# A change to a kernel

A Trainium2 kernel in raw Bass. Each change is traced through the code before it is run; then its result is given, and at the end why.

## The inputs

From the reference program:

~~~python
D_MODEL = 1024
BATCH = 1
SEQ = 1024
DEPTH = 1
GRID_W = 64
CTX_LEN = 256
N_HEADS = 8
N_KV_HEADS = 2
HEAD_DIM = 64
GROUP = N_HEADS // N_KV_HEADS
ATTN_W = N_HEADS * HEAD_DIM
KV_W = N_KV_HEADS * HEAD_DIM
WINDOW = 128
BLOCK = 128
HYENA_W = D_MODEL // 2
HYENA_ORDER = 2
FILTER_BANDS = 16
FILTER_EMB = 1 + 2 * FILTER_BANDS
FILTER_HIDDEN = 64
DECAY_TARGET = 1e-2
FAST_DECAY_PCT = 0.3
SLOW_DECAY_PCT = 1.5
ROPE_BASE = 10000.0
AXIS_ROT = HEAD_DIM // 2
N_EXPERTS = 16
EC_CAPACITY = 2
D_FF = 2048
N_BRANCHES = 2
EPS = 1e-6
NEG = -1e30
OFF_Q = 3 * HYENA_W
OFF_K = OFF_Q + ATTN_W
OFF_V = OFF_K + KV_W
OFF_G = OFF_V + KV_W
IN_W = OFF_G + N_BRANCHES * D_MODEL
kernel_name = 'hybrid_hyena_swa_ec_dit_layer'
~~~

The reference program's inputs, by name, type and shape:

~~~text
x: float32 [1, 1024, 1024]
c: float32 [1, 1024]
ctx: float32 [1, 256, 1024]
c_ctx: float32 [1024]
ada_w: float32 [1, 1024, 6144]
ada_b: float32 [1, 6144]
norm1: float32 [1, 1024]
norm2: float32 [1, 1024]
w_in: float32 [1, 1024, 4352]
conv_w: float32 [1, 3, 1536]
conv_b: float32 [1, 1536]
filt_w1: float32 [1, 33, 64]
filt_b1: float32 [1, 64]
filt_w2: float32 [1, 64, 64]
filt_b2: float32 [1, 64]
filt_w3: float32 [1, 64, 64]
filt_b3: float32 [1, 64]
filt_freq: float32 [1, 64]
filt_out: float32 [1, 64, 2048]
hyena_bias: float32 [1, 2, 512]
q_norm: float32 [1, 64]
k_norm: float32 [1, 64]
attn_sink: float32 [1, 8]
w_branch_a: float32 [1, 512, 1024]
w_branch_b: float32 [1, 512, 1024]
w_out: float32 [1, 1024, 1024]
router: float32 [1, 1024, 16]
w_gate: float32 [1, 16, 1024, 2048]
w_up: float32 [1, 16, 1024, 2048]
w_down: float32 [1, 16, 2048, 1024]
~~~

## The kernel

This version passes the check below. Parts that the changes do not touch are left out, as marked.

~~~python
from contextlib import ExitStack
import numpy as np
import concourse.bass as bass
from concourse import mybir
P = 128
D = 1024
L = 1024
LC = 256
KD = D // P
NT = L // P
NTC = LC // P
NTA = NT + NTC
LA = L + LC
HY = 512
NCH = HY // P
HC = HY // 2
ORD = 2
LQ = L // 4
FC = LQ // P
NH = 8
# ... lines 21 to 56 left out
TABLES = 10
# ... lines 58 to 116 left out
def build(nc, A, out):
    root = ExitStack()
    with root:
        taken = []
        def sem(name):
            taken.append(nc.alloc_semaphore(name=name))
            return taken[-1]
# ... lines 124 to 127 left out
        def scope(stack):
            def sb(name, shape, dt=F32):
                return stack.enter_context(nc.sbuf_tensor(name, shape, dt))
            def ps(name, shape, dt=F32):
                return stack.enter_context(nc.psum_tensor(name, shape, dt))
            return sb, ps
        g = {"nc": nc, "sem": sem, "scope": scope, "A": A, "out": out}
        sb, _ = scope(root)
# ... lines 136 to 150 left out
        g["hid"] = right.enter_context(nc.sbuf_tensor("hid", [H2, L // 2], F32, side="right"))
        with ExitStack() as s12:
            sb12, _ = scope(s12)
            g["qkv"] = sb12("qkv", [P, NTA, QKV])
            g["sil"] = sb12("sil", [P, 2, KD])
            with ExitStack() as s:
                sbh, _ = scope(s)
# ... lines 158 to 170 left out
                with ExitStack() as below:
                    sbw, _ = scope(below)
                    g["hf"] = sbw("hf", [P, 3, 512])
                    g["rows1"], g["rows2"] = sbw("rows1", [80, P]), sbw("rows2", [56, P])
                with ExitStack() as below:
                    sbw, _ = scope(below)
# ... lines 177 to 179 left out
                with ExitStack() as below:
                    sbw, _ = scope(below)
# ... lines 182 to 188 left out
                right.enter_context(nc.sbuf_tensor("dft_pad", [P, 8], F32, side="right"))
                with ExitStack() as below:
                    g["tf_lo"] = below.enter_context(nc.sbuf_tensor("dft_lo", [P, TABLES, FC, LQ], F32R, side="right"))
                with ExitStack() as below:
                    g["ti"] = below.enter_context(nc.sbuf_tensor("idft_in", [P, 8, FC, LQ], F32, side="right"))
                g["tf"] = right.enter_context(nc.sbuf_tensor("dft_in", [P, TABLES, FC, LQ], F32, side="right"))
# ... lines 195 to 201 left out
        with ExitStack() as s:
            sby, _ = scope(s)
            with ExitStack() as below:
                sbw, _ = scope(below)
                g["wo_hi"], g["wo_lo"] = (sbw(n, [P, KD, D], F32R) for n in ("wo_hi", "wo_lo"))
            with ExitStack() as below:
                sbw, _ = scope(below)
                g["ya_r"], g["yb_r"], g["wa_lo"], g["wb_lo"] = (sbw(n, [P, NCH, D], F32R)
                                                                for n in ("ya_parts", "yb_parts", "w_a_lo", "w_b_lo"))
            with ExitStack() as below:
                sbw, _ = scope(below)
                sbw("pm_first_pad", [P, 96])
                g["pm_first"] = sbw("pm_first", [P, NT, 2, HC])
            with ExitStack() as below:
                sbw, _ = scope(below)
# ... lines 217 to 219 left out
            with ExitStack() as below:
                sbw, _ = scope(below)
# ... lines 222 to 239 left out
        with ExitStack() as s:
            sbe, _ = scope(s)
# ... lines 242 to 244 left out
            with nc.Block() as block:
                @block.sync
                def _(sp):
# ... lines 248 to 257 left out
                def _(pe):
# ... lines 259 to 268 left out
                def _(act):
# ... lines 270 to 279 left out
                def _(pool):
# ... lines 281 to 286 left out
                def _(dve):
# ... lines 288 to 296 left out
def three(pe, out, a_hi, a_lo, b_hi, b_lo, start, stop):
    pe.matmul(out, a_hi, b_hi, start=start, stop=False)
    pe.matmul(out, a_hi, b_lo, start=False, stop=False)
    return pe.matmul(out, a_lo, b_hi, start=False, stop=stop)
def front(g):
    nc, sem, A = g["nc"], g["sem"], g["A"]
# ... lines 303 to 314 left out
    first, last = {}, {}
    for i, (u, _, _) in enumerate(groups):
        first.setdefault(u, i)
        last[u] = i + 1
# ... lines 319 to 323 left out
    with ExitStack() as s:
        sb, ps = g["scope"](s)
# ... lines 326 to 335 left out
        with ExitStack() as below:
            sbb, _ = g["scope"](below)
# ... lines 338 to 360 left out
        w2, w3 = (g["g2row"][0:H2, 512 + H2 * i:512 + H2 * i + H2] for i in range(2))
# ... lines 362 to 366 left out
        hid = g["hid"]
# ... lines 368 to 388 left out
        w_first = [[sem(f"w_first{u}_{half}") for half in range(2)] for u in range(2)]
        w_hi_ready, w_lo_ready = sem("w_hi_ready"), sem("w_lo_ready")
        w_hi_first, w_lo_first = ([sem(f"w_{part}_first{u}") for u in range(2)] for part in ("hi", "lo"))
# ... lines 392 to 397 left out
        turned, part_hi, part_lo = sem("turned_early"), sem("turned_hi"), sem("turned_lo")
# ... lines 399 to 425 left out
        with nc.Block() as block:
            @block.sync
            def _(sp):
# ... lines 429 to 503 left out
            def _(pool):
# ... lines 505 to 534 left out
            def _(act):
# ... lines 536 to 542 left out
                def first_high(u, q):
                    act.wait_ge(w_first[u][q // 2], 16)
                    k = slice(2 * q, 2 * q + 2)
                    act.activation(w_hi[u][:, k], w[:, u, k], ACT.Copy).then_inc(w_hi_first[u], 1)
                def high_part(u):
                    act.wait_ge(w_in[u % 2], 16 * (u // 2))
                    act.wait_ge(group_done, last[u - 2])
                    act.activation(w_hi[u % 2][:], w[:, u % 2], ACT.Copy).then_inc(w_hi_ready, 1)
                def evacuate(i):
# ... lines 552 to 554 left out
                    if i < FIRST:
                        act.activation(qkv[:, c, 0:2 * UW], src, ACT.Copy).then_inc(evacuated, 1)
                    elif u < QKV_UNITS:
                        act.activation(qkv[:, c, UW * u:UW * u + UW], src[:, 0:UW], ACT.Copy).then_inc(evacuated, 1)
                    elif u < QKV_UNITS + HY_UNITS:
# ... lines 560 to 564 left out
                        act.activation(ub[:, 1 + 512 * h:513 + 512 * h], src, ACT.Copy).then_inc(evacuated, 1)
# ... lines 566 to 578 left out
                def turned_high(job):
                    act.wait_ge(turned, job + 1)
# ... lines 581 to 621 left out
                def high_tokens(i):
# ... lines 623 to 625 left out
                    act.activation(h_hi[:, k, a:a + n], hf[:, i % 3, :n], ACT.Copy).then_inc(hi_ready, 1)
# ... lines 627 to 679 left out
            def _(dve):
# ... lines 681 to 764 left out
                def low_part(i):
# ... lines 766 to 768 left out
                    dve.tensor_tensor(h_lo[:, k, a:a + n], hf[:, i % 3, :n], h_hi[:, k, a:a + n].bitcast(F32),
                                      ALU.subtract).then_inc(lo_ready, 1)
# ... lines 771 to 957 left out
            def _(pe):
# ... lines 959 to 964 left out
                def turn_early(job):
# ... lines 966 to 976 left out
                    mm.then_inc(turned, 1)
# ... lines 978 to 1111 left out
                for i in range(EARLY, len(groups)):
                    project(i)
                    if i == EARLY + 2:
                        pe.wait_ge(sin_ready, 1)
                        pe.matmul(p_f[:], w2, hid[:], start=True, stop=True).then_inc(fz_ready, 1)
# ... lines 1117 to 1131 left out
def attention(g):
    nc, sem, A = g["nc"], g["sem"], g["A"]
# ... lines 1134 to 1136 left out
    with ExitStack() as s:
        sb, ps = g["scope"](s)
# ... lines 1139 to 1154 left out
        tf, tf_lo = g["tf"], g["tf_lo"]
# ... lines 1156 to 1187 left out
        def attention_sync(sp):
            for part in range(2):
                sp.dma_start(sel[NH * part:NH * part + NH].rearrange("m j c -> m (j c)"), A["sel"]).then_inc(small_in, 16)
# ... lines 1191 to 1208 left out
        def output_copy(act, n):
# ... lines 1210 to 1212 left out
            act.activation(o_raw[:], values_bank(n)[:], ACT.Copy).then_inc(o_copied, 1)
        def attention_scalar(act):
# ... lines 1215 to 1222 left out
            def context_copy(u):
# ... lines 1224 to 1228 left out
                act.activation(pT[n % 2][kv][:, 3:5, j, :], p_c[:, 0:LC].rearrange("p (c t) -> p c t", t=P), ACT.Copy)\
# ... lines 1230 to 1233 left out
            def high_table(m):
# ... lines 1235 to 1237 left out
                act.activation(tf_hi[:, m], tf[:, m], ACT.Copy).then_inc(table_high, 1)
            for u in range(U):
                n, h = divmod(u, NH)
                a = first_column(n)
                if u == 2:
                    act.wait_ge(small_in, 32)
                    act.activation(sel_r[:], sel[:], ACT.Copy).then_inc(sel_ready, 1)
# ... lines 1245 to 1261 left out
        def denominators(dve, n):
# ... lines 1263 to 1270 left out
            high = r_parts[:, n % 2, 0:NH]
            dve.tensor_copy(high, r[:, n % 2]).then_inc(r_step, 1)
            dve.wait_ge(r_step, 4 * n + 3)
            dve.tensor_tensor(r_parts[:, n % 2, NH:2 * NH], r[:, n % 2], high.bitcast(F32), ALU.subtract).then_inc(r_step, 1)
# ... lines 1275 to 1285 left out
        def attention_vector(dve):
            def q_low(n, bank):
                dve.wait_ge(qk_hi, n)
                for kv in range(NKV):
                    ins = dve.tensor_tensor(qS[n][rows(1 - kv), kv].rearrange("p j t -> p (j t)"), bank[rows(kv), :],
                                            qS[n][rows(kv), kv].rearrange("p j t -> p (j t)").bitcast(F32),
                                            ALU.subtract)
# ... lines 1293 to 1310 left out
            def sink_difference(n):
# ... lines 1312 to 1314 left out
                dve.tensor_tensor(es0[:, n % 2], nm[:, NH * n:NH * n + NH], sinks[:].rearrange("p j k -> p (j k)"),
                                  ALU.subtract).then_inc(es0_ready, 1)
            def low_table(m):
                dve.wait_ge(table_high, m + 1)
                dve.tensor_tensor(tf_lo[:, m], tf[:, m], tf_hi[:, m].bitcast(F32), ALU.subtract).then_inc(table_low, 1)
# ... lines 1320 to 1339 left out
        def values(pe, n, part):
            b = blocks(n)
            tiles = [(i, t) for i, t in enumerate(b)] + [(3, NT), (4, NT + 1)]
            if part >= len(tiles):
                return
            if part == 0:
# ... lines 1346 to 1349 left out
            i, t = tiles[part]
            for kv in range(NKV):
                v = HD * (NG + kv)
                mm = pe.matmul(values_bank(n)[HD * kv:HD * kv + HD, :], qkv[:, t, v:v + HD],
                               pT[n % 2][kv][:, i].rearrange("p j t -> p (j t)"),
                               start=part == 0, stop=part == len(tiles) - 1)
            if part == len(tiles) - 1:
# ... lines 1357 to 1371 left out
        def attention_tensor(pe):
# ... lines 1373 to 1376 left out
            def fill(count):
                for _ in range(count):
# ... lines 1379 to 1436 left out
def hyena(g, right, filters):
    with right, ExitStack() as outer:
        sbo, _ = g["scope"](outer)
        sbo("kspec_pad", [P, 96])
        with ExitStack() as below:
            sbb, _ = g["scope"](below)
            sbb("kspec_first", [P, FC, 2, 4, HC])
            g["pm_hi"] = sbb("pm_hi", [P, 2 * ORD - 1, NT, 2, HC], F32R)
        KS = sbo("kspec", [P, 2 * ORD, FC, 2, 4, HC])
        with ExitStack() as below:
            g["tf_again"] = g["scope"](below)[0]("dft_again", [P, 8, FC, LQ])
# ... lines 1448 to 1453 left out
        mm = pe.matmul(out, table[:, h, P * c:P * c + P], x[:, h], start=first and h == 0, stop=last and h == FC - 1)
    return mm
def split_class_sum(pe, out, hi, lo, x_hi, x_lo, c, first=True, last=True):
    for h in range(FC):
        at = slice(P * c, P * c + P)
        mm = three(pe, out, hi[:, h, at], lo[:, h, at], x_hi[:, h], x_lo[:, h], first and h == 0, last and h == FC - 1)
    return mm
def spectra(g, KS):
    nc, sem, A = g["nc"], g["sem"], g["A"]
    hid, fpm, decay, ya = g["hid"], g["fpm"], g["decay"], g["ya"]
    tf_hi, tf_lo = g["tf_hi"], g["tf_lo"]
    SETS = 2 * ORD
    with ExitStack() as s:
        sb, ps = g["scope"](s)
        with ExitStack() as below:
            pm_lo = g["scope"](below)[0]("pm_lo", [P, 2, NT, 2, HC], F32R)
# ... lines 1470 to 1490 left out
        n_done = {j: n + 1 for n, j in enumerate(jobs)}
        n_freed = {j: n + 1 for n, j in enumerate(frees)}
# ... lines 1493 to 1518 left out
        def spectra_tensor(pe):
            def filters(i, halves=range(2)):
                o, ch = i // 2, HC * (i % 2)
                for q in halves:
# ... lines 1523 to 1525 left out
                    for h in range(FC):
                        at = 2 * P * q + P * h
                        for half_, j in enumerate(two):
                            rows = slice(FH * half_, FH * half_ + FH)
# ... lines 1530 to 1533 left out
            def spectrum(i, c, odd):
# ... lines 1535 to 1537 left out
                def add(out, table, x, first=True, last=True):
                    return split_class_sum(pe, out, tf_hi[:, table], tf_lo[:, table], x[0], x[1], c, first, last)
# ... lines 1540 to 1562 left out
            for part in range(2):
                values(pe, NT - 1, part)
            turn_r(pe, NT - 1)
            spread(pe, NT - 2)
            for part in range(2, 5):
                values(pe, NT - 1, part)
# ... lines 1569 to 1595 left out
        def spectra_scalar(act):
            def high_part(i, n):
                q = Q[n]
                act.wait_ge(pm_whole, 4 * i + n + 1)
                act.activation(high_at(i)[:, FC * q:FC * q + FC], pm_at(i)[:, FC * q:FC * q + FC], ACT.Copy)\
                   .then_inc(pm_high, 1)
            def even_copy(i, c):
# ... lines 1603 to 1606 left out
                act.activation(cp[:, k % 2].rearrange("p z n -> p (z n)"), pj[:, pair[j], 0], ACT.Copy).then_inc(cp_ready, 1)
# ... lines 1608 to 1626 left out
        def spectra_vector(dve):
# ... lines 1628 to 1648 left out
            def low_part(i, n):
                tiles = slice(FC * Q[n], FC * Q[n] + FC)
                dve.wait_ge(pm_high, 4 * i + n + 1)
                dve.tensor_tensor(pm_lo_at(i)[:, tiles], pm_at(i)[:, tiles], high_at(i)[:, tiles].bitcast(F32),
                                  ALU.subtract).then_inc(pm_ready, 1)
# ... lines 1654 to 1659 left out
            def even(i, c):
# ... lines 1661 to 1666 left out
                dve.tensor_tensor(half[:, k % 2, 1], cp[:, k % 2], other, ALU.subtract).then_inc(freed, 1)
            def both(i, c):
# ... lines 1669 to 1675 left out
                dve.tensor_tensor(k4[:, 1], half[:, k % 2], odd, ALU.subtract).then_inc(freed, 1)
# ... lines 1677 to 1711 left out
def convolve(g, KS):
    nc, sem, A = g["nc"], g["sem"], g["A"]
# ... lines 1714 to 1716 left out
    with ExitStack() as s:
        sb, ps = g["scope"](s)
        sb("dft_again_space", [P, 8, FC, LQ])
        ut = sb("ut", [P, 2, 2, 2, FC, HC])
        cp, cp_other = sb("cp", [P, 2, 4 * HC]), g["gate_rows"]
        wa = sb("wave_a", [P, 2, 4, HC])
# ... lines 1723 to 1730 stand in the diff
        p_b = ps("p_branch", [P, 512])
        acc = ps("p_acc", [P, 2, 4, LQ])
        gate_in, ti_in = sem("gate_in"), sem("ti_in")
# ... lines 1734 to 1739 stand in the diff
        gated = sem("gated")
        g["merge_in"] = sem("merge_in")
        spectrum_done, spectrum_read, v_in, tf_in, ks_ready = g["spectra_sems"]
        S_LAST = 8 * SETS
        through_banks = [("turn", 0), ("forward", 0), ("forward", 1), ("turn", 1), ("forward", 2), ("forward", 3),
                         ("turn", 2), ("forward", 4), ("forward", 5), ("turn", 3), ("forward", 6), ("forward", 7)]
        def first_bank(kind, i):
            return 4 * through_banks.index((kind, i))
        def convolve_sync(sp):
            def load_columns(j):
                if j >= 2:
                    sp.wait_ge(branch_done, j - 1)
                sp.dma_start(w2[:, j % 2], A["w_branch_b"][0][:, P * j:P * j + P].rearrange("(c p) n -> p c n", p=P))\
                  .then_inc(w2_in[j % 2], 16)
            def load_gate(i):
                if i:
                    sp.wait_ge(gated, 2 * i)
                else:
                    sp.wait_ge(emptied, first_bank("forward", 1) + 4)
                at = HY * (i // 2 + 1) + HC * (i % 2)
                sp.dma_start(gate[:], g["z_dram"][at:at + HC, :].rearrange("(c p) t -> p c t", p=P)).then_inc(gate_in, 16)
            def load_merge_input(i, tile, src):
                sp.wait_ge(spec_ready, 2 * FC * (i + 1))
                sp.dma_start(tile, src.rearrange("(c p) n -> p c n", p=P)).then_inc(g["merge_in"], 16)
            sp.wait_ge(spectrum_done, S_LAST)
            load_columns(0)
            for i in range(2):
                sp.wait_ge(g["y_stored"][i], 32 * (NT // 2))
            sp.dma_start(y2[:], g["yb_dram"][:, 0:512].rearrange("(c p) t -> p c t", p=P)).then_inc(y2_in, 16)
            load_columns(1)
# ... lines 1770 to 1786 stand in the diff
                pe.wait_ge(ti_in, 16)
            if c == 0 and i:
                pe.wait_ge(gated, 2 * i)
            for sign, terms in enumerate((((0, 0), (1, 0), (1, 1), (2, 1)), ((0, 1), (2, 0), (3, 0), (3, 1)))):
                pe.wait_ge(spec_ready, 2 * k + sign + 1)
                for j in range(2):
                    for q, z in terms:
                        mm = pe.matmul(acc[:, j, q, :], spec[:, k % 2, sign, q % 2, z, P * j:P * j + P],
                                       ti[:, 2 * q + z, c, :], start=c == 0 and (q, z) in ((0, 0), (2, 1)),
                                       stop=c == FC - 1 and (q, z) in ((0, 1), (3, 1)))
                    if sign:
                        mm.then_inc(b_done, 1)
# ... lines 1799 to 1819 left out
        def turned_half(act, i, par):
            for q2 in range(2):
                n = first_bank("turn", i) + 2 * par + q2
                act.wait_ge(filled, n + 1)
                act.activation(values_at(i)[:, par, q2].rearrange("p h n -> p (h n)"), pj[:, n % BANKS], ACT.Copy)\
                   .then_inc(emptied, 1)
        g["turn_half"], g["turned_half"] = turn_half, turned_half
        def convolve_tensor(pe):
# ... lines 1828 to 1832 left out
            def forward(k):
                i, c = divmod(k, FC)
                for odd in range(2):
                    for bank in range(2):
                        n = first_bank("forward", k) + 2 * odd + bank
                        pe.wait_ge(emptied, n - BANKS + 1)
                        for z in range(2):
                            q = 2 * bank + 1 if odd else 2 * (bank ^ z)
                            mm = class_sum(pe, pj[:, n % BANKS, HC * z:HC * z + HC], tf[:, 2 * q + z],
# ... lines 1842 to 1881 stand in the diff
        def branch_copy(act, j):
            act.wait_ge(branch_done, j + 1)
            if j:
                act.wait_ge(branch_stored, 16 * j)
            act.activation(staged[:], p_b[:], ACT.Copy).then_inc(branch_read, 1)
            act.wait_ge(branch_read, j + 1)
            act.dma_start(g["mb_dram"][P * j:P * j + P, :], staged[:]).then_inc(branch_stored, 16)
        def convolve_scalar(act):
            def turned(i):
                for par in range(2):
                    turned_half(act, i, par)
            def transformed(k):
                for odd in range(2):
                    for bank in range(2):
                        n = first_bank("forward", k) + 2 * odd + bank
                        act.wait_ge(filled, n + 1)
                        if k in (1, 2):
                            act.wait_ge(x_read, k + 1)
                        if k > 2:
                            act.wait_ge(step, steps_before(k - 1) + 2)
                        into = (cp, cp_other)[bank][:, odd].rearrange("p (a z n) -> p a z n", a=2, z=2)
                        found = pj[:, n % BANKS].rearrange("p (z n) -> p z n", z=2)
# ... lines 1904 to 1929 stand in the diff
                    pool.wait_ge(emptied, first_bank("forward", k) + 2 * odd + 2)
                    if k > 2:
# ... lines 1932 to 1937 stand in the diff
            dve.wait_ge(gate_in, 16 * (i + 1))
            for j in range(2):
                dve.wait_ge(b_done, 2 * FC * (i + 1) - 1 + j)
# ... lines 1941 to 1946 stand in the diff
            steps = 0
            def spectral(k):
                nonlocal steps
                i, c = divmod(k, FC)
                one, other = (m[:].rearrange("p o (a z n) -> p o a z n", a=2, z=2) for m in (cp, cp_other))
                for odd in (((slice(0, 1), slice(1, 2)), (slice(0, 2),))[k] if k < 2 else ()):
# ... lines 1953 to 1956 left out
                    dve.wait_ge(x_read, k + 2)
                for sums in (summed if k >= 2 else ()):
                    dve.wait_ge(sums, 16 * (k - 1))
                if k:
                    dve.wait_ge(spec_ready, 2 * k)
                x4 = wb[:].rearrange("p z (a b) n -> p b a z n", b=2)
# ... lines 1963 to 1968 stand in the diff
                dve.wait_ge(step, steps + 1)
                dve.tensor_tensor(wb[:], wb[:], KS[:, i, c, ::-1], ALU.mult).then_inc(step, 1)
                dve.tensor_tensor(wa[:, 0], wa[:, 0], wa[:, 1], ALU.subtract).then_inc(step, 1)
                dve.wait_ge(step, steps + 3)
                dve.tensor_tensor(wa[:, 1], wb[:, 0], wb[:, 1], ALU.add).then_inc(step, 1)
                steps += 4
                dve.wait_ge(step, steps)
                y = wa[:].rearrange("p z (g h) n -> p h g z n", h=2)
                dve.tensor_tensor(uv[:, 0], y[:, 0], y[:, 1], ALU.add).then_inc(step, 1)
# ... lines 1978 to 1983 stand in the diff
                dve.tensor_tensor(spec[:, k % 2, 0], uv[:, :, 0], uv[:, :, 1], ALU.add).then_inc(spec_ready, 1)
                dve.tensor_tensor(spec[:, k % 2, 1], uv[:, :, 0], uv[:, :, 1], ALU.subtract).then_inc(spec_ready, 1)
            for i in range(2):
# ... lines 1987 to 1994 stand in the diff
        g["convolve_sems"] = spec_ready, gated, b_done, emptied, branch_read, branch_stored
    return ((convolve_sync,), (convolve_tensor, convolve_tensor_last), (convolve_scalar, convolve_scalar_last),
            (convolve_vector, convolve_vector_last), convolve_gpsimd)
def merge(g):
    nc, sem, A = g["nc"], g["sem"], g["A"]
    ident, mod, A2, ring = g["ident"], g["mod"], g["A2"], g["ring"]
    ya, yb, wa, wb = g["ya"], g["yb"], g["wa"], g["wb"]
    mT_hi, mT_lo, wo_hi, wo_lo = g["mT_hi"], g["mT_lo"], g["wo_hi"], g["wo_lo"]
    wa_hi, wb_hi = ([m[:, j, 512:L].rearrange("p (c n) -> p c n", c=NCH) for j in range(KD)] for m in (mT_hi, mT_lo))
# ... lines 2004 to 2006 left out
    with ExitStack() as s:
        sb, ps = g["scope"](s)
        sb("merge_inputs", [P, 3, NCH, D])
        with ExitStack() as below:
            x_parts = g["scope"](below)[0]("x_parts", [P, NCH, 512], F32R)
        x_new = sb("x_new", [P, XB, D])
        second = slice(512, L)
        ya_lo = [g["ya_r"][:, c, second] for c in range(NCH)]
        yb_lo = [g["yb_r"][:, c, second] for c in range(NCH)]
        ya_hi = [x_parts[:, c] for c in range(NCH)]
        yb_hi = [g["late_r"][:, 0], g["late_r"][:, 1], g["yb_r"][:, 2, 0:512], g["yb_r"][:, 3, 0:512]]
        with ExitStack() as below:
            step_half = g["scope"](below)[0]("step_half", [P, 2, D], BF16)
# ... lines 2020 to 2061 left out
        above_ready, counted, below_counted = sem("above_ready"), sem("counted"), sem("below_counted")
# ... lines 2063 to 2077 left out
        n_job = {j: i + 1 for i, j in enumerate(jobs + [("s", 7)])}
        def half(n):
            return slice(512 * n, 512 * n + 512)
        spec_ready, gated, b_done, emptied, branch_read, branch_stored = g["convolve_sems"]
# ... lines 2082 to 2101 left out
        def merge_sync(sp):
            sp.wait_ge(spec_ready, 2 * SPECTRA)
            for i in range(M):
# ... lines 2105 to 2112 left out
                if i == 1:
# ... lines 2114 to 2117 left out
                    for q, row in enumerate((g["g1row"], g["g2row"])):
# ... lines 2119 to 2138 left out
        def branch_a(pe, t, chunks):
            for c in chunks:
                mm = pe.matmul(pj[:, t % 4, 0], wa[:, c, P * t:P * t + P], ya[:, c, half(0)], start=c == 0, stop=c == NCH - 1)
# ... lines 2142 to 2147 left out
        def merge_tensor(pe):
            def project(t, n, ks=range(KD)):
# ... lines 2150 to 2157 left out
                for k in ks:
                    if t == 0 and n == 0 and k in (0, 6, 7):
                        pe.wait_ge(wo_low, max(k + 1, 6))
                    at = slice(P * t, P * t + P)
                    mm = three(pe, pj[:, rows_pair(t), n], mT_hi[:, k, at], mT_lo[:, k, at],
# ... lines 2163 to 2180 left out
            def fill(count):
                for _ in range(count):
# ... lines 2183 to 2190 left out
            for t in range(2):
                branch_a(pe, t, range(3, NCH)).then_inc(job, 1)
            for kind, t in jobs[2:]:
                if kind == "m":
# ... lines 2195 to 2197 left out
                    column = slice(P * j, P * j + P)
                    if h == 0:
                        mm = branch_a(pe, t, range(NCH))
                    branches = ((wa_hi[j], wa_lo, ya_hi, ya_lo), (wb_hi[j], wb_lo, yb_hi, yb_lo))
                    for br, (w_hi, w_lo, y_hi, y_lo) in enumerate(branches if h else ()):
                        if j == 0:
                            pe.wait_ge(y_low, 2 * NCH)
                        pe.wait_ge(w_low, 2 * j + br + 1)
                        for c in range(NCH):
                            mm = three(pe, pj[:, t % 4, br], w_hi[:, c], w_lo[:, c, column], y_hi[c], y_lo[c],
                                       c == 0, c == NCH - 1)
# ... lines 2209 to 2243 left out
                else:
# ... lines 2245 to 2248 left out
                    for k in range(KD):
                        if k % 4 == 0:
                            pe.wait_ge(h_ready, 2 * t + k // 4 + 1)
                        group = slice(32 * (k % 4), 32 * (k % 4) + 32)
# ... lines 2253 to 2280 left out
        def merge_scalar_first(act):
            act.wait_ge(g["merge_in"], 48)
            act.wait_ge(gated, 6)
            act.wait_ge(spec_ready, 2 * SPECTRA - 2)
            for y, y_hi, _, c in early_parts:
                act.activation(y_hi[c], y[:, c, second], ACT.Copy).then_inc(y_high, 1)
        def merge_scalar(act):
            def out_high(k, n):
                act.activation(wo_hi[:, k, half(n)], wo[:, k, half(n)], ACT.Copy).then_inc(wo_high, 1)
            act.wait_ge(b_done, 2 * SPECTRA)
            act.wait_ge(branch_stored, 16 * KD)
            for n, (y, y_hi, _, c) in enumerate(late_parts):
                act.wait_ge(gated, min(7 + n, 8))
                act.activation(y_hi[c], y[:, c, second], ACT.Copy).then_inc(y_high, 1)
            for i in range(M):
                h, j = divmod(i, KD)
                if i < KD:
                    for w, w_hi in ((wa, wa_hi), (wb, wb_hi)):
                        act.activation(w_hi[i], w[:, :, P * i:P * i + P], ACT.Copy).then_inc(w_high, 1)
# ... lines 2300 to 2308 left out
                act.activation(mT_hi[:, j, half(h)], ta[:, i % 2], ACT.Copy).then_inc(mt_hi, 1)
# ... lines 2310 to 2320 left out
            def turned(t, n):
                act.wait_ge(job, n_job[("i" if (t, n) == (NT - 1, 1) else "h", t)])
                if t == 0:
                    act.wait_ge(mt_lo, M)
                if t >= 2:
                    act.wait_ge(job, n_job[("l", t - 2)])
                act.activation(h2[:, t % 2, 4 * n:4 * n + 4, :].rearrange("p k m -> p (k m)"), pj[:, 2, n], ACT.Copy)\
                   .then_inc(h_ready, 1)
# ... lines 2329 to 2331 left out
            def logit_parts(t):
                act.wait_ge(job, n_job[("l", t)])
                act.activation(parts_of_logits, packed_bank(t), ACT.Copy).then_inc(logit_parts_copied, 1)
# ... lines 2335 to 2337 left out
            for t in range(NT - 1):
# ... lines 2339 to 2343 left out
                for n in range(2 if t else 0):
                    turned(t - 1, n)
# ... lines 2346 to 2348 left out
            for n in range(2):
                turned(NT - 2, n)
# ... lines 2351 to 2356 left out
            turned(NT - 1, 0)
            square(NT - 1, 1)
            turned(NT - 1, 1)
# ... lines 2360 to 2364 left out
            act.activation(xn[:, (NT - 1) % 2, :], x_new[:, (NT - 1) % XB, :], ACT.Copy, scale=rs[:, NT - 1:NT])\
# ... lines 2366 to 2368 left out
            act.activation(g["affT"], pj[0:AFF, 2, 0], ACT.Copy).then_inc(aff_copied, 1)
            act.wait_ge(aff_copied, 1)
            act.wait_ge(xn_stored[0], 16 * (NT // 2))
        def merge_gpsimd(pool):
            pool.wait_ge(spec_ready, 2 * SPECTRA)
# ... lines 2374 to 2376 left out
            for n in range(2 * KD):
                j, br = divmod(n, 2)
                w, w_hi, w_lo = ((wa, wa_hi, wa_lo), (wb, wb_hi, wb_lo))[br]
                column = slice(P * j, P * j + P)
# ... lines 2381 to 2383 left out
                pool.tensor_tensor(w_lo[:, :, column], w[:, :, column], w_hi[j].bitcast(F32), ALU.subtract)\
# ... lines 2385 to 2387 left out
        def merge_vector_first(dve):
            for n, (y, y_hi, y_lo, c) in enumerate(early_parts):
                dve.wait_ge(y_high, n + 1)
                dve.tensor_tensor(y_lo[c], y[:, c, second], y_hi[c].bitcast(F32), ALU.subtract).then_inc(y_low, 1)
        def merge_vector(dve):
            def out_low(k, n):
                dve.wait_ge(wo_high, NO * n + k + 1)
                dve.tensor_tensor(wo_lo[:, k, half(n)], wo[:, k, half(n)], wo_hi[:, k, half(n)].bitcast(F32),
                                  ALU.subtract).then_inc(wo_low, 1)
# ... lines 2397 to 2412 left out
            def merged_low(i):
                h, j = divmod(i, KD)
                dve.wait_ge(mt_hi, i + 1)
                dve.tensor_tensor(mT_lo[:, j, half(h)], ta[:, i % 2], mT_hi[:, j, half(h)].bitcast(F32), ALU.subtract)\
                   .then_inc(mt_lo, 1)
            for n, (y, y_hi, y_lo, c) in enumerate(late_parts):
                dve.wait_ge(y_high, NCH + n + 1)
                dve.tensor_tensor(y_lo[c], y[:, c, second], y_hi[c].bitcast(F32), ALU.subtract).then_inc(y_low, 1)
# ... lines 2421 to 2445 left out
            def row_root(t):
                c = slice(t, t + 1)
# ... lines 2448 to 2465 left out
            def exponents(t):
# ... lines 2467 to 2469 left out
                dve.tensor_scalar(lg[:, t], lg[:, t], mxl[:, t:t + 1], None, ALU.subtract).then_inc(sm_step, 1)
# ... lines 2471 to 2529 left out
            for t in range(NT):
                dve.tensor_scalar(chosen[:, t], slots, counts[:, 2, t:t + 1], float(P * (NT - 1 - t)),
                                  ALU.subtract, ALU.is_equal).then_inc(chosen_ready, 1)
# ... lines 2533 to 2538 left out
            for v in range(3):
                dve.wait_ge(parts_step, 3 + 2 * v)
                dve.tensor_copy(gate_parts[:, :, v], first_gates[:, v % 2]).then_inc(parts_step, 1)
                if v < 2:
                    dve.wait_ge(parts_step, 4 + 2 * v)
                    dve.tensor_tensor(first_gates[:, (v + 1) % 2], first_gates[:, v % 2], gate_parts[:, :, v],
                                      ALU.subtract).then_inc(parts_step, 1)
# ... lines 2546 to 2565 left out
def experts(g):
    nc, sem, A = g["nc"], g["sem"], g["A"]
# ... lines 2568 to 2570 left out
    with ExitStack() as s:
        sb, ps = g["scope"](s)
# ... lines 2573 to 2577 left out
        with ExitStack() as below:
            sbb, _ = g["scope"](below)
# ... lines 2580 to 2591 left out
        p_b = ps("p_b", [P, 2, 512])
# ... lines 2593 to 2596 left out
        as_float, turned, kept = sem("as_float"), sem("turned"), sem("kept")
# ... lines 2598 to 2624 left out
        def experts_gpsimd(pool):
# ... lines 2626 to 2630 left out
            for m, i in enumerate(SPLIT):
                pool.wait_ge(split_high, m + 1)
                pool.tensor_tensor(r_lo[:, m % PARTS], ring[:, i], r_hi[:, m % PARTS].bitcast(F32),
                                   ALU.subtract).then_inc(split_low, 1)
# ... lines 2635 to 2653 left out
        def experts_scalar(act):
            def high_part(e, i, before=None):
# ... lines 2656 to 2660 left out
                act.activation(r_hi[:, i % PARTS], ring[:, i % RAW], ACT.Copy).then_inc(hi_ready, 1)
            def split_part(m):
# ... lines 2663 to 2666 left out
                act.activation(r_hi[:, m % PARTS], ring[:, i], ACT.Copy).then_inc(split_high, 1)
            def turn_x(e, q, n, bank):
# ... lines 2669 to 2675 left out
                act.activation(x_hi[:, 4 * q:4 * q + 4, :], xf[:, q], ACT.Copy).then_inc(turn_hi, 1)
            def body(e, first, last):
                for i in range(EU):
# ... lines 2679 to 2688 left out
                    if i in TURN_AT:
# ... lines 2690 to 2695 left out
                        act.activation(a_hi[:, 4 * q:4 * q + 4, :].rearrange("p k m -> p (k m)"), p_t[:, q % 2],
                                       ACT.Copy).then_inc(turn_hi, 1)
# ... lines 2698 to 2703 left out
        def experts_vector(dve):
            def low_part(e, i):
                dve.wait_ge(hi_ready, EU * e + i + 1 - NATIVE)
                dve.tensor_tensor(r_lo[:, i % PARTS], ring[:, i % RAW], r_hi[:, i % PARTS].bitcast(F32),
                                  ALU.subtract).then_inc(lo_ready, 1)
# ... lines 2709 to 2711 left out
            def turn_x(q, n):
                dve.wait_ge(turn_hi, n + 1)
                dve.tensor_tensor(x_lo[:, 4 * q:4 * q + 4, :], xf[:, q], x_hi[:, 4 * q:4 * q + 4, :].bitcast(F32),
                                  ALU.subtract).then_inc(turn_lo, 1)
            def product_of_halves(e, c, i):
                dve.wait_ge(silu_ready, FH2 * e + c + 1)
                dve.wait_ge(unit_done, EU * e + i + 1)
                dve.tensor_tensor(au[:], au[:], p_b[:], ALU.mult).then_inc(au_ready, 1)
            def activations_low(e, q):
                dve.wait_ge(turn_hi, turns(e, q))
                dve.tensor_tensor(a_lo[:, 4 * q:4 * q + 4, :].rearrange("p k m -> p (k m)"), p_t[:, q % 2],
                                  a_hi[:, 4 * q:4 * q + 4, :].rearrange("p k m -> p (k m)").bitcast(F32),
                                  ALU.subtract).then_inc(turn_lo, 1)
# ... lines 2725 to 2771 left out
            def copy_lists():
                dve.wait_ge(turned, 1)
                dve.tensor_copy(lists[:], p_c[:, 0].rearrange("p (v n) -> p v n", v=2)[:, :, 0:AFF])\
                   .then_inc(lists_ready, 1)
            def merge_lists():
# ... lines 2777 to 2780 left out
                dve.scalar_tensor_tensor(out=apart[:], in0=second[1], scalar=float(L // 2), in1=first[1],
                                         op0=ALU.add, op1=ALU.subtract).then_inc(kept, 1)
# ... lines 2783 to 2811 left out
        def experts_tensor(pe):
# ... lines 2813 to 2899 left out
            def turn_lists():
                pe.wait_ge(as_float, 1)
                pe.transpose(p_c[:, 0, 0:AFF], vals[:], ident[0:AFF, 0:AFF])
                pe.transpose(p_c[:, 0, 256:256 + AFF], idx_f[:], ident[0:AFF, 0:AFF]).then_inc(turned, 1)
# ... lines 2904 to 2934 left out
    A = {n[3:]: nc.dram_tensor(n, a.shape, mybir.dt.from_np(a.dtype), kind="ExternalInput").ap()
         for n, a in arrays.items()}
# ... lines 2937 to 2940 left out
~~~

## The check

Each version is built for the chip and then run in the instruction-level simulator with its race detector on. The run must end, and the outputs must be finite and agree with the reference within bounds. A version can fail by a data race, a semaphore race, a deadlock, NaN or inf, wrong values, a read of memory that it has not written, or a refusal by the build. The simulator fills memory that was never written with NaN and refuses most reads of bytes that still belong to an earlier tile.

## Change 1, to the kernel above

~~~diff
--- before.py
+++ after.py
@@ -1723,8 +1723,14 @@
         wb = sb("wave_b", [P, 2, 4, HC])
         spec = sb("spec", [P, 2, 2, 2, 2, HC])
         gate = sb("gate_in", [P, 2, L])
+        with ExitStack() as below:
+            sbb, _ = g["scope"](below)
+            y2_lo, w2_lo = sbb("yb_early_lo", [P, NCH, 512], F32R), sbb("wb_columns_lo", [P, 2, NCH, P], F32R)
         y2 = sb("yb_early", [P, NCH, 512])
         w2 = sb("wb_columns", [P, 2, NCH, P])
+        w2_hi = sb("wb_columns_hi", [P, NCH, P], F32R)
+        first_tables = g["tf_lo"][:, 0:NCH // 2].rearrange("p t c n -> p t (c n)")
+        y2_halves = (slice(0, NCH // 2), g["yb_r"][:, 0:NCH // 2, 0:512]), (slice(NCH // 2, NCH), first_tables)
         staged = g["hid"]
         first_ut = g["fpm"][:].rearrange("p a q (h n) -> p a q h n", h=FC)
         pj = ps("p_j", [P, BANKS, 512])
@@ -1734,6 +1740,7 @@
         y2_in, w2_in = sem("yb_early_in"), [sem(f"wb_columns_in{i}") for i in range(2)]
         branch_done, branch_read, branch_stored = sem("branch_done"), sem("branch_read"), sem("branch_stored")
         filled, emptied, b_done = sem("bank_filled"), sem("bank_emptied"), sem("back_done")
+        early_high, early_low = sem("branch_early_high"), sem("branch_early_low")
         x_read = sem("x_read")
         summed = [sem(f"banks_summed{i}") for i in range(2)]
         step, spec_ready = sem("wave_step"), sem("spec_ready")
@@ -1770,17 +1777,17 @@
             sp.dma_start(ti[:].rearrange("p m c n -> p (m c n)"), A["idft"]).then_inc(ti_in, 16)
             load_gate(0)
             load_columns(2)
+            load_gate(1)
             load_columns(3)
             load_columns(4)
-            load_gate(1)
-            load_columns(5)
             load_merge_input(0, g["yb"][:, :, 512:L], g["yb_dram"][:, 512:L])
             load_gate(2)
+            load_columns(5)
+            load_merge_input(1, g["wa"][:], A["w_branch_a"][0])
             load_columns(6)
-            load_merge_input(1, g["wa"][:], A["w_branch_a"][0])
+            load_merge_input(2, g["wb"][:], A["w_branch_b"][0])
             load_gate(3)
             load_columns(7)
-            load_merge_input(2, g["wb"][:], A["w_branch_b"][0])
         def back(pe, k):
             i, c = divmod(k, FC)
             if k == 0:
@@ -1842,40 +1849,40 @@
                                            values_at(i)[:, odd, q // 2], c)
                         mm.then_inc(filled, 1)
             def branch(j):
-                if j == 0:
-                    pe.wait_ge(y2_in, 16)
-                pe.wait_ge(w2_in[j % 2], 16 * (j // 2 + 1))
+                pe.wait_ge(early_low, j + 3)
                 if j:
                     pe.wait_ge(branch_read, j)
                 for c in range(NCH):
-                    mm = pe.matmul(p_b[:], w2[:, j % 2, c, :], y2[:, c, :], start=c == 0, stop=c == NCH - 1)
+                    high = y2_halves[c // 2][1]
+                    mm = three(pe, p_b[:], w2_hi[:, c, :], w2_lo[:, j % 2, c, :], high[:, c % 2], y2_lo[:, c, :],
+                               c == 0, c == NCH - 1)
                 mm.then_inc(branch_done, 1)
             pe.wait_ge(tf_in, 16)
             forward(0)
             forward(1)
-            branch(0)
             turn(1)
-            branch(1)
             forward(2)
-            branch(2)
             back(pe, 0)
             forward(3)
+            branch(0)
             back(pe, 1)
-            branch(3)
+            branch(1)
             turn(2)
             forward(4)
             back(pe, 2)
+            branch(2)
             forward(5)
             back(pe, 3)
-            branch(4)
+            branch(3)
             turn(3)
             forward(6)
             back(pe, 4)
+            branch(4)
             forward(7)
+            back(pe, 5)
             branch(5)
-            back(pe, 5)
+            back(pe, 6)
             branch(6)
-            back(pe, 6)
             branch(7)
         def convolve_tensor_last(pe):
             back(pe, 7)
@@ -1904,26 +1911,45 @@
                         act.activation(into[:, 0], found, ACT.Copy)
                         act.activation(into[:, 1, ::-1] if odd else into[:, 1], found, ACT.Copy,
                                        scale=-1.0 if bank else 1.0).then_inc(emptied, 1)
+            def rows_high():
+                act.wait_ge(y2_in, 16)
+                act.wait_ge(spec_ready, 4)
+                for part, high in y2_halves:
+                    act.activation(high, y2[:, part], ACT.Copy).then_inc(early_high, 1)
+            def columns_high(j):
+                act.wait_ge(w2_in[j % 2], 16 * (j // 2 + 1))
+                if j:
+                    act.wait_ge(branch_done, j)
+                act.activation(w2_hi[:], w2[:, j % 2], ACT.Copy).then_inc(early_high, 1)
             act.wait_ge(ks_ready, N)
             act.wait_ge(spectrum_read, S_LAST)
             transformed(0)
             transformed(1)
+            turned(1)
+            transformed(2)
+            rows_high()
+            columns_high(0)
+            transformed(3)
             branch_copy(act, 0)
-            turned(1)
+            columns_high(1)
             branch_copy(act, 1)
-            transformed(2)
-            branch_copy(act, 2)
-            transformed(3)
-            branch_copy(act, 3)
+            columns_high(2)
             turned(2)
             transformed(4)
+            branch_copy(act, 2)
+            columns_high(3)
             transformed(5)
-            branch_copy(act, 4)
+            branch_copy(act, 3)
+            columns_high(4)
             turned(3)
             transformed(6)
+            branch_copy(act, 4)
+            columns_high(5)
             transformed(7)
             branch_copy(act, 5)
+            columns_high(6)
             branch_copy(act, 6)
+            columns_high(7)
         def convolve_gpsimd(pool):
             for k in range(2, N):
                 for odd in range(2):
@@ -1932,6 +1958,7 @@
                         pool.wait_ge(summed[odd], 16 * (k - 2))
                     pool.dma_start(cp[:, odd], cp_other[:, odd], accum_op=ALU.add).then_inc(summed[odd], 16)
         def convolve_scalar_last(act):
+            branch_copy(act, 6)
             branch_copy(act, 7)
         def gating(dve, i):
             s_ = i % 2
@@ -1941,6 +1968,13 @@
                 dve.tensor_tensor(ya[:, 2 * s_ + j, :].rearrange("p (n q) -> p n q", q=4),
                                   acc[:, j].rearrange("p q n -> p n q"),
                                   gate[:, j].rearrange("p (n q) -> p n q", q=4), ALU.mult).then_inc(gated, 1)
+        def rows_low(dve):
+            for n, (part, high) in enumerate(y2_halves):
+                dve.wait_ge(early_high, n + 1)
+                dve.tensor_tensor(y2_lo[:, part], y2[:, part], high.bitcast(F32), ALU.subtract).then_inc(early_low, 1)
+        def columns_low(dve, j):
+            dve.wait_ge(early_high, j + 3)
+            dve.tensor_tensor(w2_lo[:, j % 2], w2[:, j % 2], w2_hi[:].bitcast(F32), ALU.subtract).then_inc(early_low, 1)
         def convolve_vector(dve):
             half = wa[:].rearrange("p o (a z) n -> p o a z n", z=2)
             uv = wb[:].rearrange("p u (g z) n -> p u g z n", z=2)
@@ -1963,6 +1997,9 @@
                 e, o = (half if k < 2 else one)[:, 0], (half if k < 2 else one)[:, 1]
                 dve.tensor_tensor(x4[:, 0], e, o, ALU.add).then_inc(step, 1)
                 dve.tensor_tensor(x4[:, 1], e, o, ALU.subtract).then_inc(step, 1)
+                if k == 2:
+                    rows_low(dve)
+                    columns_low(dve, 0)
                 steps += 2
                 dve.wait_ge(step, steps)
                 dve.tensor_tensor(wa[:], wb[:], KS[:, i, c], ALU.mult).then_inc(step, 1)
@@ -1978,6 +2015,8 @@
                 dve.tensor_tensor(uv[:, 1, 0], y[:, 0, 0], y[:, 1, 0], ALU.subtract).then_inc(step, 1)
                 dve.tensor_tensor(uv[:, 1, 1, ::-1], y[:, 0, 1], y[:, 1, 1], ALU.subtract).then_inc(step, 1)
                 steps += 3
+                if k == 7:
+                    columns_low(dve, 7)
                 dve.wait_ge(step, steps)
                 if k >= 2:
                     dve.wait_ge(b_done, 2 * (k - 1))
@@ -1987,8 +2026,12 @@
                 dve.wait_ge(g["y_stored"][i], 32 * (NT // 2))
             for k in range(N):
                 spectral(k)
+                if 2 <= k <= 6:
+                    columns_low(dve, k - 1)
                 if k >= 2 and k % FC == 0:
                     gating(dve, k // FC - 1)
+                if k == 6:
+                    columns_low(dve, 6)
         def convolve_vector_last(dve):
             gating(dve, SETS - 1)
             dve.wait_ge(gated, 2 * SETS)
~~~

### Trace

1. The hunks, in order.
 - Buffers: adds `y2_lo` and `w2_lo` in a closed scope below `y2` and `w2`; adds `w2_hi` (`[P, 4, 128]`, 2 KiB per partition); adds `y2_halves`, over `yb_r[:, 0:2, 0:512]` and `tf_lo[:, 0:2]`.
 - Semaphores: adds `early_high` and `early_low`.
 - Sync queue: reorders the gate, column and merge loads.
 - PE: `branch(j)` uses `three`, waits on `early_low`, and each branch moves later.
 - ACT: adds `rows_high` and `columns_high`, and moves the `branch_copy` calls.
 - ACT tail: `convolve_scalar_last` gains `branch_copy(act, 6)`.
 - DVE: adds `rows_low` and `columns_low` and places them around `spectral` and `gating`.

2. Space and aliasing. `y2_lo` is 4*512*4 = 8192 bytes and `w2_lo` is 2*4*128*4 = 4096. `y2` and `w2` have the same sizes and start where the closed scope started, so each low part lies exactly on its source. `dve.tensor_tensor(w2_lo[:, j % 2], w2[:, j % 2], ...)` therefore runs in place, element on element. Only `w2_hi` adds space. A full total cannot be formed from the printed lines.

3. Does `first_tables` overlap `ti`, which is live here? `dft_lo` is 10*2*256*4 = 20480 bytes on the right side and `idft_in` is 16384 bytes from the same edge. `ti` covers tables 2 to 9 if right-side allocation grows downward, which leaves tables 0 and 1 as a 4096-byte region. The view is `[P, 2, 512]`, matching `y2[:, 2:4]`. Its former PE readers finish before `sp.wait_ge(spectrum_done, S_LAST)`, which precedes the `y2` load, and `rows_high` waits `y2_in`. The `yb_r` half carries an extra `spec_ready` 4 wait; its other tenants stand partly in lines left out.

4. Operands. `three` multiplies F32R by F32R into `p_b`, 128 by 512 fp32, one bank. `w2_hi[:, c, :]` is `[128, 128]`, `high[:, c % 2]` is `[128, 512]`, and start and stop fall on c = 0 and c = 3. Legal.

5. Counts. `rows_high` raises `early_high` to 2, and `columns_high(j)` raises it to j+3. `rows_low` waits 1 and 2, and `columns_low(j)` waits j+3. `early_low` reaches j+3 after `columns_low(j)`, which is what `branch(j)` waits for. ACT and DVE each call j = 0 to 7 in order: DVE has 0 inside `spectral(2)`, 1 to 5 after `spectral(2)` to `spectral(6)`, 6 after `gating(2)`, and 7 inside `spectral(7)`.

6. Reuse of `w2_hi` and `w2`. `columns_high(j)` waits `branch_done` j, so `branch(j-1)` is finished, and that branch waited for `columns_low(j-1)`. `load_columns(j)` waits `branch_done` j-1, which covers the former tenant of slot j%2. Both reuses are ordered.

7. Is there a cycle in the first trips? PSUM has 8 banks; `p_b` takes 1 and `acc` takes 4, so `pj` has at most 3.
 - `rows_high` needs `spec_ready` 4, from `spectral(1)`. `rows_low` inside `spectral(2)` needs `early_high` 3 at most, issued on ACT before `transformed(3)`.
 - `transformed(3)` needs the two `step` increments of `spectral(2)` that stand before `rows_low`. PE then runs `forward(3)` and `branch(0)`.
 - `columns_high(1)` needs `branch_done` 1; DVE waits for it after `spectral(2)`, whose `b_done` 2 comes from `back(pe, 0)`, ahead of `branch(0)`. No cycle.

8. Middle trip. `load_gate(1)` now precedes `load_columns(3)` and waits `gated` 2. `gating(0)` needs `b_done` 4 from `back(pe, 1)`, which stands before `branch(1)`. `columns_high(3)` needs column load 3, so it follows. `load_gate(2)` before `load_columns(5)` waits `gated` 4, which needs `back(pe, 3)`, standing before `branch(3)`. Both are satisfiable.

9. End. `columns_high(6)` needs `branch_done` 6 and `w2_in[0]` 64. `load_columns(6)` waits `branch_done` 5. `gating(2)` needs `back(pe, 5)`, before `branch(5)`. `load_gate(3)` waits `gated` 6 before `load_columns(7)`, and `columns_low(7)` follows inside `spectral(7)`. PE reaches `branch(7)` with `early_low` 10 and `branch_read` 7. No cycle.

10. Calls of `branch_copy` on ACT: 0, 1, 2, 3, 4, 5 and then, on a context line after `columns_high(6)`, `branch_copy(act, 6)`. It was not removed. `convolve_scalar_last` now begins with `branch_copy(act, 6)` again, then 7. Does any wait make the repeat harmless?

11. First call with j = 6: waits `branch_done` 7 and `branch_stored` 96, copies `p_b` to `staged`, raises `branch_read` to 7, waits for it, and starts a DMA that will raise `branch_stored` to 112. Second call: `branch_done` 7 is already met, and `branch_stored` 96 was met before the first call's DMA was issued. So `act.activation(staged[:], p_b[:], ...)` rewrites `staged` with nothing ordering it after the DMA that still reads `staged`. Issuing both from ACT does not help: the Trainium skill's DMA page states that a transfer runs on separate engines and only its full completion increment shows it has finished.

12. The same second copy reads `p_b`. `branch(7)` starts once `pe.wait_ge(branch_read, j)` sees 7, given by the first copy, and `early_low` reaches 10. Its twelve matmuls write `p_b`. The second copy waits only for `branch_done` 7, that is for `branch(6)`, so it is unordered against them. By the Trainium skill's PSUM page, a TensorE write and a ScalarE read in one bank and quadrant at once is a collision.

13. Could a routine between the two calls close this? `merge_scalar_first` may stand there; the call sites are left out. Its waits are `merge_in` 48, `gated` 6 and `spec_ready` 14. None carries `branch_stored` 112 or `branch_done` 8.

14. Further damage: the second call's `act.wait_ge(branch_read, j + 1)` asks for 7, already met, so its DMA can read `staged` before the second activation has written it. Then `branch_copy(act, 7)` waits `branch_stored` 112 while the two j = 6 DMAs may both be in flight, so different increments can meet it. The merge's wait for 16*8 = 128 also no longer proves the eighth row block stored.

15. Ranking: shapes, split counts and the reordered queues close on the printed lines. The duplicate `branch_copy(act, 6)` leaves `staged` unordered against its DMA and `p_b` unordered against `branch(7)`, on every schedule. The ambiguous `branch_stored` wait comes after it. The forecast is a data race at the repeated copy.

Verdict before the run: it fails with a data race (chance of passing: 3 in 100).

### Result

The version failed with a data race.

~~~text
RaceCondition: Single-core race (core 0)
WRITE(hid) without proper synchronization with prior op READ(hid) that updates branch_stored to 112, but this WRITE only waited on branch_stored >= 96 since its last clear or decrement (4 increments before that are not counted). The prior op is SDMA packets on HWDGE queue of Activation (qActDynamicHW) engines 0,1,2,3,4,5,6,7,8,9,10,11,12,13,14,15 (#28 on engine 0).
Prior Instruction I-9445 : ACT DMACopy wait:S[branch_read]>=7 out=[dt.float32@mb_dram_set+393216:[[512, 128], [1, 512]]] in=[dt.float32@hid_set:[[512, 128], [1, 512]]] queue=qActDynamicHW mode=Copy oob_is_err=True cce_op=AluOpType.bypass single_packet=False ant_dge_precooked=True  update:S[branch_stored]+=16
Current Instruction I-9458 : ACT Activation wait:S[branch_stored]>=96 out=[dt.float32@hid_set:[[512, 128], [1, 512]]] in=[dt.float32@p_branch_set:[[512, 128], [1, 512]], 0, 1, 0] func=ActivationFunctionType.Copy  update:S[branch_read]++1
~~~

## Trying a fix

Steps 10 and 11 found this. I-9445 is the first j = 6 DMA, raising `branch_stored` to 112; I-9458 is the repeated `branch_copy(act, 6)`, still waiting for 96, rewriting `staged` (`hid`). The repair must leave one j = 6 call; the earlier, already reached, stays.

~~~diff
--- before.py
+++ after.py
@@ -1959,5 +1959,4 @@
                     pool.dma_start(cp[:, odd], cp_other[:, odd], accum_op=ALU.add).then_inc(summed[odd], 16)
         def convolve_scalar_last(act):
-            branch_copy(act, 6)
             branch_copy(act, 7)
         def gating(dve, i):
~~~

With one call per j, `branch_read` ends at 8 and `branch_stored` at 128, and `branch_copy(act, 7)` waits for 112, which only the first seven stores can supply. `branch(7)` still gets `branch_read` 7 from the kept call, and no copy reads `p_b` beside it. Space is unchanged. The remaining risk is a later fault that the race hid, chiefly a merge tenant of `tf_lo` or `yb_r` in left-out lines; it looks small. Chance of passing: 87 in 100.

The patched version passed the check.

The pass confirms that one j = 6 call ends the race, and the kept call runs through. It shows no fault hidden behind it in the simulator; the patched version was not run on a chip. The patch cures the fault: no wait is added and the split branch of the change stays. It gives up only the repeated copy and store. Dropping the earlier j = 6 call and keeping the later one would also leave one call per j; that was not run, and its call sites are left out.

## Why change 1 failed

Before the change, each j was copied once, so a call's wait for `16 * j` covered every earlier `branch_copy` DMA out of `staged`. By the Trainium skill's DMA page, only the full completion increment shows that a transfer has finished.

A chip could be harmed too: the SDMA engines are not held back by ACT's queue, so if the second copy reads `p_b` after `branch(7)` has begun to write it, rows 768 to 895 of `mb_dram` could receive wrong data (not run).

The trace in hindsight. The forecast was right; steps 10 and 11 decided it. One clause of step 1 is false: not each branch moves later, since `branch(7)` stood last in `convolve_tensor`, after `back(pe, 6)` and `branch(6)`, and still does. Nothing in the forecast rests on it. Step 3 rested partly on left-out lines and on an assumed right-side layout; step 13 rested on left-out call sites. The pass of the patched version bears out step 3's answer, though not the layout it assumed, and in the simulator only. That version has no second j = 6 call, so it says nothing about step 13; there the message does, for `branch_stored`. The `p_b` overlap of step 12 and the `branch_stored` and `branch_read` doubts of step 14 stem from the same call; the patched version does not have them, and no message shows them.

To carry over. When a change adds or moves a call, count the calls that remain: a helper that waits for a fixed count such as `16 * j` does not wait for its own earlier DMA when it runs twice with the same j.
